# A change to a kernel

A Trainium2 kernel in raw Bass. Each change is traced through the code before it is run; then its result is given, and at the end why.

## The inputs

From the reference program:

~~~python
D_MODEL = 1024
BATCH = 1
SEQ = 1024
DEPTH = 1
HEAD_DIM = 64
N_Q_HEADS = 16
N_KV_HEADS = 4
Q_PER_KV = N_Q_HEADS // N_KV_HEADS
ATTN_WIDTH = N_Q_HEADS * HEAD_DIM
KV_WIDTH = N_KV_HEADS * HEAD_DIM
DILATED_PATTERNS = ((128, 1), (512, 4), (2048, 16))
ATTN_BLOCK = 128
ROPE_THETA = 10000.0
SSM_HEADS = 16
SSM_HEAD_DIM = 64
SSM_WIDTH = SSM_HEADS * SSM_HEAD_DIM
SSM_STATE = 128
SSM_GROUPS = 2
SSM_HEADS_PER_GROUP = SSM_HEADS // SSM_GROUPS
BC_WIDTH = SSM_GROUPS * SSM_STATE
CONV_WIDTH = 4
CONV_CHANNELS = SSM_WIDTH + 2 * BC_WIDTH
SSD_CHUNK = 128
DT_MIN = 0.001
DT_MAX = 0.1
A_INIT_MIN = 1.0
A_INIT_MAX = 16.0
MIX_WIDTH = ATTN_WIDTH + SSM_WIDTH
IN_SPLITS = (
    ATTN_WIDTH,
    ATTN_WIDTH + KV_WIDTH,
    ATTN_WIDTH + 2 * KV_WIDTH,
    ATTN_WIDTH + 2 * KV_WIDTH + CONV_CHANNELS,
    ATTN_WIDTH + 2 * KV_WIDTH + CONV_CHANNELS + SSM_WIDTH,
)
IN_PROJ_COLS = IN_SPLITS[-1] + SSM_HEADS
D_FF = 2816
MACARON_WEIGHT = 0.5
NORM_EPS = 1e-6
~~~

The reference program's inputs, by name, type and shape:

~~~text
x: float32 [1, 1024, 1024]
positions: int32 [1, 1024]
ffn1_pre_norm: float32 [1, 1024]
ffn1_w_gate: float32 [1, 1024, 2816]
ffn1_w_up: float32 [1, 1024, 2816]
ffn1_w_down: float32 [1, 2816, 1024]
ffn1_post_norm: float32 [1, 1024]
mix_pre_norm: float32 [1, 1024]
w_in: float32 [1, 1024, 4112]
conv_w: float32 [1, 4, 1536]
conv_b: float32 [1, 1536]
dt_bias: float32 [1, 16]
a_log: float32 [1, 16]
d_skip: float32 [1, 16]
ssm_norm: float32 [1, 1024]
w_out: float32 [1, 2048, 1024]
mix_post_norm: float32 [1, 1024]
ffn2_pre_norm: float32 [1, 1024]
ffn2_w_gate: float32 [1, 1024, 2816]
ffn2_w_up: float32 [1, 1024, 2816]
ffn2_w_down: float32 [1, 2816, 1024]
ffn2_post_norm: float32 [1, 1024]
~~~

## The kernel

This version passes the check below. Parts that the changes do not touch are left out, as marked.

~~~python
from contextlib import ExitStack
import numpy as np
import concourse.bass as bass
from concourse import mybir
F32 = mybir.dt.float32
FR = mybir.dt.float32r
I32 = mybir.dt.int32
ALU = mybir.AluOpType
ACT = mybir.ActivationFunctionType
P = 128
S = 1024
D = 1024
KT = D // P
HALF = 512
NH2 = S // HALF
FF = 2816
FT = FF // P
FG = FT // 2
HD = 64
HEADS = 16
KVH = 4
CH = S // P
# ... lines 23 to 29 left out
NORM_COLS = {"ffn1_pre": 0, "ffn1_post": 8, "mix_pre": 16, "mix_post": 24, "ffn2_pre": 32, "ffn2_post": 40}
CONVW, CONVB, SSMN, DSK, INVF, EPSC = 48, 96, 108, 116, 124, 125
NCOLS = 126
# ... lines 33 to 41 left out
def build(nc, a):
    with ExitStack() as ctx:
        sems = {}
        def sem(name):
            if name[:3] in ("f1_", "f2_"):
                name = "ff_" + name[3:]
            if name not in sems:
                sems[name] = ctx.enter_context(nc.semaphore(name))
            return sems[name]
        map_base = -(-nc.sbuf_base // 64) * 64
        def at(name, kb, shape, dt=F32):
            return nc.alloc_sbuf_tensor_at(name, shape, dt, offset=map_base + int(kb * KB))
        def wait(eng, name, value):
            if not isinstance(value, int) or value > 0:
                eng.wait_ge(sem(name), value + (FFN_COUNTS[name[3:]] if name[:3] == "f2_" else 0))
        nh = at("norm_hi", 0, [P, KT, S], FR)
        nl = at("norm_lo", 32, [P, KT, S], FR)
# ... lines 59 to 64 left out
        raww = at("raw_tile", 152, [P, KT, P])
        wh = at("tile_hi", 156, [P, 2, KT, P], FR)
        wl = at("tile_lo", 164, [P, 2, KT, P], FR)
# ... lines 68 to 75 left out
        rb = at("rstd_rows", 192, [P, S])
        cos = at("cos", 196, [P, S])
        sin = at("sin", 200, [P, S])
# ... lines 79 to 81 left out
        rot = at("rot", 205.5, [P, P])
        cols = at("cols", 206, [P, NCOLS])
        rc0 = at("rms_col", 206.5, [P, CH])
        rc = at("rstd_col", 206.53125, [P, CH])
        hcols = at("half_post_cols", 206.5625, [P, 48])
        ang = at("angle", 172, [P, S])
        turns = at("turns", 176, [P, S])
        qh = at("q_hi", 64, [P, 2, S], FR)
        ql = at("q_lo", 72, [P, 2, S], FR)
        kh = at("k_hi", 80, [P, S], FR)
        kl = at("k_lo", 84, [P, S], FR)
        vg = at("v_hi_lo", 88, [P, CH, 2, HD], FR)
        pe0 = at("probs_even", 92, [P, 4, 7 * P])
        pe1 = at("probs_odd", 106, [P, 4, 8 * P])
        pth = at("probs_t_hi", 122, [P, 2, 4, P], FR)
        ptl = at("probs_t_lo", 126, [P, 2, 4, P], FR)
        attg = at("att_group", 130, [P, 2, S])
        mask = at("mask", 138, [P, S])
        vall = at("v_all", 142, [P, CH, 256])
        dtr = at("dt_raw", 150, [P, CH, HEADS])
        nmax = at("neg_max", 150.5, [P, 8])
# ... lines 103 to 110 stand in the diff
        xbc = at("xbc", 64, [P, XBC_T, S])
        cv = at("conv_in", 112, [P, 2, S + 4])
        ct = at("conv_out", 121, [P, 2, S])
        zt = at("z_scaled", 129, [P, 2, S])
# ... lines 115 to 133 left out
        psum = ctx.enter_context(nc.psum_tensor("psum", [P, 8, 512], F32))
        def banks(b, n=1):
            return psum[:, b:b + n, :].rearrange("p b n -> p (b n)")
        x1 = nc.dram_tensor("x1_scratch", (KT, P, S), F32).ap()
# ... lines 138 to 140 left out
        cum = nc.dram_tensor("cum_scratch", (P, P), F32).ap()
        def past(t, name):
            per = {"in": 16 * KT // 2, "out": 16 * KT, "a_sq": 2 * KT, "a_sum": 2 * KT}.get(name, KT)
            return per * (int(t[1]) if name in ("hi", "lo", "sq", "sum") else int(t[1]) - 1)
        RSTD = {t: n + 1 for n, t in enumerate(
            ("t0_pre", "t1_post", "t1_pre", "gt0", "gt1", "t2_post", "t2_pre", "t3_post"))}
        def tile_of(ap, n):
            return ap[bass.ds(n, 1)].rearrange("a p ... -> (a p) ...") if not isinstance(n, int) else ap[n]
        block = ctx.enter_context(nc.Block())
        def rstd_pe_cols(pe, ready, value):
            pe.wait_ge(sem(ready), value)
            for c in range(CH):
                mm = pe.matmul(psum[:, 6, c:c + 1], sqs[:, c * P:(c + 1) * P], ones[:, 0:1], start=True, stop=True)
            mm.then_inc(sem("rstd_sum_cols"), 1)
        def rstd_act(act, t, n):
            act.wait_ge(sem("rstd_sum_cols"), RSTD[t])
            act.activation(rc0[:], psum[:, 6, 0:CH], ACT.Sqrt, bias=cols[:, EPSC:EPSC + 1], scale=1.0 / n)\
               .then_inc(sem("rstd_rms"), 1)
            act.wait_ge(sem("rstd_row_mm"), RSTD[t])
            act.copy(rb[:], banks(4, 2)).then_inc(sem("rstd_rb"), 1)
        def rstd_dve(v, t):
            v.wait_ge(sem("rstd_rms"), RSTD[t])
            v.reciprocal(rc[:], rc0[:]).then_inc(sem("rstd_rc"), 1)
            v.wait_ge(sem("rstd_rc"), RSTD[t])
            v.tensor_tensor(diag[:], ident[:].unsqueeze(1).to_broadcast([P, CH, P]),
                            rc[:].unsqueeze(2).to_broadcast([P, CH, P]), ALU.mult).then_inc(sem("rstd_diag"), 1)
        def rstd_pe_rows(pe, t):
            pe.wait_ge(sem("rstd_diag"), RSTD[t])
            for h in range(NH2):
                mm = pe.matmul(banks(4 + h), ones[:], diag[:, 4 * h:4 * h + 4, :].rearrange("p a b -> p (a b)"),
                               start=True, stop=True)
            mm.then_inc(sem("rstd_row_mm"), 1)
        def post_act(act, t, done, base):
            for h in range(NH2):
                for d in range(KT):
                    n = past(t, "a_sq") + h * KT + d
                    wait(act, done, base + h * KT + d + 1)
                    if h or d >= 4:
# ... lines 179 to 195 stand in the diff
                                       in1=nh[:, k, :].bitcast(F32), op0=ALU.mult, op1=ALU.subtract)\
                 .then_inc(sem("turn_lo"), 1)
            for k in range(KT):
                if post is not None:
                    v.wait_ge(sem("rstd_rb"), RSTD[t + "_post"])
                    v.tensor_tensor(acc[:, k, :], acc[:, k, :], rb[:], ALU.mult).then_inc(sem("turn_scaled"), 1)
                    v.wait_ge(sem(f"turn_in{k % 2}"), past(t, "in") + 16 * (k // 2 + 1))
                    v.wait_ge(sem("turn_scaled"), past(t, "scaled") + k + 1)
                    v.scalar_tensor_tensor(out=acc[:, k, :], in0=acc[:, k, :], scalar=post[:, k:k + 1],
# ... lines 205 to 213 stand in the diff
                else:
                    act.wait_ge(sem(f"x_in{k}"), 16)
                act.activation(nh[:, k, :], acc[:, k, :], ACT.Copy, scale=cols[:, pre + k:pre + k + 1])\
                   .then_inc(sem("turn_hi"), 1)
# ... lines 218 to 223 stand in the diff
                if k == 0:
                    g.tensor_copy(sqs[:], sq[:, 0, :]).then_inc(sem("turn_sum"), 1)
                else:
                    g.wait_ge(sem("turn_sum"), past(t, "sum") + k)
                    g.tensor_tensor(sqs[:], sqs[:], sq[:, k % 2, :], ALU.add).then_inc(sem("turn_sum"), 1)
        def ffn_sp(sp, p, wgu, wd, start):
            start(sp)
            sp.dma_start(rawg[:], wgu[0]).then_inc(sem(p + "_gu_in"), 16)
            sp.dma_start(raww[:], wd[0]).then_inc(sem(p + "_d_in"), 16)
# ... lines 233 to 237 left out
        def ffn_pe(pe, p, t):
# ... lines 239 to 243 left out
            def body(i, first):
                for s in range(2):
                    wait(pe, p + "_gu_lo", 2 * i + s + 1)
                    if first and s == 0:
                        for k in range(KT):
                            pe.wait_ge(sem("turn_lo"), past(t, "lo") + k + 1)
                            for h in range(NH2):
                                for m in range(2):
                                    mm = pair(2 * h + m, s, m, k, h)
# ... lines 253 to 267 left out
                        pe.wait_ge(sem("rstd_rb"), RSTD[t + "_pre"])
# ... lines 269 to 282 left out
        def down_dve(v, p, i, first, last=False, t=None, between=None):
# ... lines 284 to 308 left out
        def ffn_act(act, p, t, between):
            def gu_hi(j, s, used):
                wait(act, p + "_gu_in", 16 * j + 16)
                wait(act, p + "_gu_mm", used)
                act.copy(guh[:, s], rawg[:]).then_inc(sem(p + "_gu_hi"), 1)
            def d_hi(j, s, used):
                wait(act, p + "_d_in", 16 * j + 16)
                wait(act, p + "_down_mm", used)
                act.copy(wh[:, s], raww[:]).then_inc(sem(p + "_d_hi"), 1)
            def body(i, more):
                for s in range(2):
                    for h in range(NH2):
# ... lines 321 to 326 left out
                        act.copy(acth[:, s, h * HALF:(h + 1) * HALF], tu[:]).then_inc(sem(p + "_act_hi"), 1)
                    if more:
                        gu_hi(2 * i + 2 + s, s, 4 * i + 2 * s + 2)
# ... lines 330 to 339 stand in the diff
                body(i, True)
            body(FG - 1, False)
            yield
        def ffn_dve(v, p, t, t_next, between):
            def gu_lo(j, s):
                wait(v, p + "_gu_hi", j + 1)
                v.tensor_tensor(gul[:, s], rawg[:], guh[:, s].bitcast(F32), ALU.subtract).then_inc(sem(p + "_gu_lo"), 1)
            def d_lo(j, s):
                wait(v, p + "_d_hi", j + 1)
                v.tensor_tensor(wl[:, s], raww[:], wh[:, s].bitcast(F32), ALU.subtract).then_inc(sem(p + "_d_lo"), 1)
            def body(i, first, more):
                for s in range(2):
                    for h in range(NH2):
# ... lines 353 to 358 left out
                        v.tensor_tensor(tu[:], banks(2 * h + 1), rb[:, x], ALU.mult).then_inc(sem(p + "_up"), 1)
                        wait(v, p + "_up", u + 1)
                        wait(v, p + "_silu", u + 1)
                        v.tensor_tensor(tu[:], ts[:], tu[:], ALU.mult).then_inc(sem(p + "_prod"), 1)
                        wait(v, p + "_act_hi", u + 1)
                        v.tensor_tensor(actl[:, s, x], tu[:], acth[:, s, x].bitcast(F32), ALU.subtract)\
                         .then_inc(sem(p + "_act_lo"), 1)
                    if more and s == 0:
                        gu_lo(2 * i + 2, 0)
                down_dve(v, p, i, first, not more, t_next, (lambda: gu_lo(2 * i + 3, 1)) if more else None)
# ... lines 369 to 378 stand in the diff
            with v.Fori(1, FG - 1) as i:
                body(i, False, True)
            body(FG - 1, False, False)
            yield
        FFN_ACC = 16 * (FG - 1)
# ... lines 384 to 404 left out
        def proj_pe(pe, q, n, slot, bank, gate=None, free=None):
            pe.wait_ge(sem(q + "_w_lo"), n + 1)
            for h in range(NH2):
# ... lines 408 to 410 left out
                for k in range(KT):
                    if gate and h == 0:
                        pe.wait_ge(sem("turn_lo"), past(gate, "lo") + k + 1)
                    pe.matmul(banks(bank + h), wh[:, slot, k, :], nh[:, k, x], start=(k == 0), stop=False)
                    pe.matmul(banks(bank + h), wh[:, slot, k, :], nl[:, k, x], start=False, stop=False)
                    mm = pe.matmul(banks(bank + h), wl[:, slot, k, :], nh[:, k, x], start=False, stop=(k == KT - 1))
                mm.then_inc(sem(q + "_mm"), 1)
        def w_hi(act, q, n, slot, used):
            act.wait_ge(sem(q + "_w_in"), 16 * n + 16)
            wait(act, q + "_mm", used)
            act.copy(wh[:, slot], raww[:]).then_inc(sem(q + "_w_hi"), 1)
        def w_lo(v, q, n, slot):
            v.wait_ge(sem(q + "_w_hi"), n + 1)
            v.tensor_tensor(wl[:, slot], raww[:], wh[:, slot].bitcast(F32), ALU.subtract).then_inc(sem(q + "_w_lo"), 1)
        def w_sp(sp, q, src, count):
            sp.dma_start(raww[:], src[0]).then_inc(sem(q + "_w_in"), 16)
            with sp.Fori(1, count) as n:
# ... lines 428 to 485 stand in the diff
                    pe.matmul(o, qh[b:b + 64, hh // 2, q], kl[b:b + 64, ks], start=False, stop=False)
                    mm = pe.matmul(o, ql[b:b + 64, hh // 2, q], kh[b:b + 64, ks], start=False, stop=True)
                mm.then_inc(sem("at_score"), 1)
            def turn(i, j):
                n = NT * g + cnt(i, j)
                if j == 0:
                    pe.wait_ge(sem("at_norm"), 32 * g + 4 * i + 4)
                wait(pe, "at_t_lo", n - 1)
                for hh in range(4):
                    mm = pe.transpose(psum[:, 4 + cnt(i, j) % 2, hh * P:(hh + 1) * P],
                                      probs(i, hh)[:, j * P:(j + 1) * P], ident[:])
                mm.then_inc(sem("at_t_mm"), 1)
            def values(i, j):
                n = NT * g + cnt(i, j)
# ... lines 500 to 603 stand in the diff
                wait(v, "at_norm", n - 3)
                v.sem_inc(sem("at_softmax_go"), 1)
                v.wait_ge(sem("mask_in"), 16)
                v.tensor_tensor_reduce(probs(i, hh)[:, 0:w], banks(2 * (hh % 2), 2)[:, 0:w], mask[:, S - w:S],
                                       -1.0, 3.0e38, ALU.add, ALU.min, nmax[:, c:c + 1]).then_inc(sem("at_max"), 1)
            def recip(i, hh):
# ... lines 610 to 654 stand in the diff
                    wait(pe, "xz_read", 2 * n - 2)
                proj_pe(pe, "xz", n, s, 2 * s, None, free)
            pe.wait_ge(sem("at_max"), 32 * KVH)
# ... lines 658 to 712 left out
            v.wait_ge(sem("att_out"), 16 * KVH)
# ... lines 714 to 886 left out
                v.wait_ge(sem("rstd_rb"), RSTD[f"gt{g}"])
# ... lines 888 to 914 left out
            pe.wait_ge(sem("rstd_rb"), RSTD["gt0"])
# ... lines 916 to 964 left out
            pe.wait_ge(sem("rstd_rb"), RSTD["gt1"])
# ... lines 966 to 970 left out
        def _(sp):
            sp.dma_start(cols[:], a["cols"]).then_inc(sem("consts_in"), 16)
# ... lines 973 to 979 left out
            sp.dma_start(raww[:], a["d1"][0]).then_inc(sem("f1_d_in"), 16)
            sp.dma_start(sin[:].bitcast(I32), a["pos"]).then_inc(sem("pos_in"), 16)
            with sp.Fori(1, FT) as j:
                wait(sp, "f1_gu_lo", j)
                sp.dma_start(rawg[:], tile_of(a["gu1"], j)).then_inc(sem("f1_gu_in"), 16)
                wait(sp, "f1_d_lo", j)
# ... lines 986 to 1010 stand in the diff
            sp.dma_start(mixed[2 * KVH - 2:2 * KVH].rearrange("t p s -> p t s"), attg[:]).then_inc(sem("att_out"), 16)
            with sp.Fori(1, XBC_T) as n:
                sp.wait_ge(sem("xz_w_lo"), n)
                sp.dma_start(raww[:], tile_of(a["w_xz"], n)).then_inc(sem("xz_w_in"), 16)
            for n in range(Z_T):
                if XBC_T + n < XBC_T + Z_T:
                    sp.wait_ge(sem("xz_w_lo"), XBC_T + n)
                    sp.dma_start(raww[:], a["w_xz"][XBC_T + n]).then_inc(sem("xz_w_in"), 16)
# ... lines 1019 to 1029 left out
            def rows_in(c):
                src = cum[bass.ds(c * HEADS, HEADS)] if not isinstance(c, int) else cum[c * HEADS:(c + 1) * HEADS]
# ... lines 1032 to 1047 left out
            sp.wait_ge(sem("att_out"), 16 * KVH)
# ... lines 1049 to 1052 left out
            sp.wait_ge(sem("turn_out"), past("t2", "out"))
            turn_sp(sp, "t2", x1, x2)
            with sp.Fori(1, FT) as j:
                wait(sp, "f2_gu_lo", j)
                sp.dma_start(rawg[:], tile_of(a["gu2"], j)).then_inc(sem("f2_gu_in"), 16)
                wait(sp, "f2_d_lo", j)
                sp.dma_start(raww[:], tile_of(a["d2"], j)).then_inc(sem("f2_d_in"), 16)
            sp.wait_ge(sem("turn_out"), past("t3", "out"))
            turn_sp(sp, "t3", x2, a["out"])
            sp.wait_ge(sem("turn_out"), past("t3", "out") + 16 * KT)
        @block.tensor
        def _(pe):
            pe.wait_ge(sem("consts_in"), 16 * 5)
# ... lines 1066 to 1074 stand in the diff
            with pe.Fori(1, CH) as c:
                ssd_pe(pe, c)
            gate_pe(pe)
            out_pe(pe)
            rstd_pe_cols(pe, "turn_a_sum", past("t2", "a_sum") + 2 * KT)
            rstd_pe_rows(pe, "t2_post")
            ffn_pe(pe, "f2", "t2")
            rstd_pe_cols(pe, "turn_a_sum", past("t3", "a_sum") + 2 * KT)
            rstd_pe_rows(pe, "t3_post")
# ... lines 1084 to 1099 stand in the diff
            att_act(act, KVH - 1, False, False)
            xz_act(act)
            ssd_prep_act(act)
            ssd_act(act, 0)
            with act.Fori(1, CH) as c:
                ssd_act(act, c)
            gate_act(act)
# ... lines 1107 to 1115 stand in the diff
            rstd_act(act, "t3_post", D)
        @block.vector
        def _(v):
# ... lines 1119 to 1133 stand in the diff
            att_dve(v, KVH - 1, False, False)
            xz_dve(v)
            ssd_prep_dve(v)
            ssd_dve(v, 0)
            with v.Fori(1, CH) as c:
                ssd_dve(v, c)
            v.wait_ge(sem("sd_yt"), CH)
# ... lines 1141 to 1149 stand in the diff
            turn_dve(v, "t3", hcols[:, 40:48], None)
        @block.gpsimd
# ... lines 1152 to 1160 stand in the diff
            turn_pool(g, "t2")
def shape_constants():
    r = np.arange(P)
    ident = np.eye(P)
    tri = (r[:, None] <= r[None, :]) * 1.0
    rot = np.zeros((P, P))
# ... lines 1167 to 1226 left out
~~~

## The check

Each version is built for the chip and then run in the instruction-level simulator with its race detector on. The run must end, and the outputs must be finite and agree with the reference within bounds. A version can fail by a data race, a semaphore race, a deadlock, NaN or inf, wrong values, a read of memory that it has not written, or a refusal by the build. The simulator fills memory that was never written with NaN and refuses most reads of bytes that still belong to an earlier tile. The race detector takes semaphore waits and drains, with what follows from them, as order. Queue order serves between TensorE's matmuls and transposes, except in the row-tile case below; on another engine it does not order a compute instruction's write after an earlier compute instruction's read, whatever the distance. It also counts as data races, when nothing orders them, two engines on one PSUM bank and 32-partition quadrant, reads included; two matmuls from different row tiles of one tiling mode into one bank and quadrant; and two Pool instructions in which different Q7 cores both read or both write the same 16 partitions, the cores being counted from each operand's start partition. A wait on an engine's compute instruction covers its earlier compute instructions. Most reads of SBUF or PSUM bytes last written under another tensor's name are refused, padding included.

## Change 1, to the kernel above

~~~diff
--- before.py
+++ after.py
@@ -103,8 +103,8 @@
         den = at("denom", 150.53125, [P, 8])
         rden = at("denom_recip", 150.5625, [P, 8])
         qr = at("q_raw", 172, [P, S])
-        qt = at("q_rotated", 176, [P, S])
-        ovt = at("out_lo_part", 180, [64, HALF])
+        qn = at("q_k_next", 176, [P, 3, S])
+        ovt = at("out_lo_part", 188, [64, HALF])
         vraw = at("v_weights_raw", 92, [P, KT, 272])
         vwh = at("v_weights_hi", 101, [P, KT, 272], FR)
         vwl = at("v_weights_lo", 110, [P, KT, 272], FR)
@@ -179,17 +179,18 @@
                         act.wait_ge(sem("turn_a_sum"), n - 3)
                     act.activation(sqa[:, d % 4, :], acc[:, d, h * HALF:(h + 1) * HALF], ACT.Square)\
                        .then_inc(sem("turn_a_sq"), 1)
-        def turn_sp(sp, t, src, dst):
+        def turn_sp(sp, t, src, dst, after=lambda k: None):
             sp.wait_ge(sem("turn_a_sum"), past(t, "a_sum") + 2 * KT)
             for k in range(KT):
                 if k >= 2:
                     sp.wait_ge(sem("turn_x"), past(t, "x") + k - 1)
                     sp.dma_start(dst[k - 2], acc[:, k - 2, :]).then_inc(sem("turn_out"), 16)
                 sp.dma_start(xs[:, k % 2, :], src[k]).then_inc(sem(f"turn_in{k % 2}"), 16)
+                after(k)
             for k in range(KT - 2, KT):
                 sp.wait_ge(sem("turn_x"), past(t, "x") + k + 1)
                 sp.dma_start(dst[k], acc[:, k, :]).then_inc(sem("turn_out"), 16)
-        def turn_dve(v, t, post, pre):
+        def turn_dve(v, t, post, pre, after=lambda k: None):
             def lo(k):
                 v.wait_ge(sem("turn_hi"), past(t, "hi") + k + 1)
                 v.scalar_tensor_tensor(out=nl[:, k, :], in0=acc[:, k, :], scalar=cols[:, pre + k:pre + k + 1],
@@ -205,9 +206,11 @@
                                            in1=xs[:, k % 2, :], op0=ALU.mult, op1=ALU.add).then_inc(sem("turn_x"), 1)
                 if pre is not None and k >= 1:
                     lo(k - 1)
+                    after(k - 1)
             if pre is not None:
                 lo(KT - 1)
-        def turn_act(act, t, post, pre):
+                after(KT - 1)
+        def turn_act(act, t, post, pre, after=lambda k: None):
             for k in range(KT):
                 if post is not None:
                     act.wait_ge(sem("turn_x"), past(t, "x") + k + 1)
@@ -218,6 +221,7 @@
                 if k >= 2:
                     act.wait_ge(sem("turn_sum"), past(t, "sum") + k - 1)
                 act.activation(sq[:, k % 2, :], acc[:, k, :], ACT.Square).then_inc(sem("turn_sq"), 1)
+                after(k)
         def turn_pool(g, t):
             for k in range(KT):
                 g.wait_ge(sem("turn_sq"), past(t, "sq") + k + 1)
@@ -330,10 +334,8 @@
                 if more:
                     for s in range(2):
                         d_hi(2 * i + 2 + s, s, 16 * i + 16)
-            for s in range(2):
-                gu_hi(s, s, 0)
-                d_hi(s, s, 0)
-            yield
+            yield lambda k: {0: lambda: gu_hi(0, 0, 0), 5: lambda: d_hi(0, 0, 0), 6: lambda: gu_hi(1, 1, 0),
+                             7: lambda: d_hi(1, 1, 0)}.get(k, lambda: None)()
             body(0, True)
             between(act)
             with act.Fori(1, FG - 1) as i:
@@ -369,10 +371,8 @@
                 if more:
                     for s in range(2):
                         d_lo(2 * i + 2 + s, s)
-            for s in range(2):
-                gu_lo(s, s)
-                d_lo(s, s)
-            yield
+            yield lambda k: {0: lambda: gu_lo(0, 0), 5: lambda: d_lo(0, 0), 6: lambda: gu_lo(1, 1),
+                             7: lambda: d_lo(1, 1)}.get(k, lambda: None)()
             v.wait_ge(sem("rstd_rb"), RSTD[t + "_pre"])
             body(0, True, True)
             between(v)
@@ -428,58 +428,86 @@
                 sp.wait_ge(sem(q + "_w_lo"), n)
                 sp.dma_start(raww[:], tile_of(src, n)).then_inc(sem(q + "_w_in"), 16)
         NT = sum(i + 1 for i in range(CH))
+        PIECES_OF_UNIT = (2, 2, 2, 2, 1, 1, 0, 0)
         def cnt(i, j):
             return sum(x + 1 for x in range(i)) + j
-        def events(i):
-            half = (i + 1) // 2
-            nxt = [("score", i + 1, hh) for hh in range(4)] if i + 1 < CH else []
-            blocks = [("block", i, j) for j in range(i + 1)]
-            return nxt[:2] + blocks[:half] + nxt[2:] + blocks[half:]
+        def att_events(more):
+            ev = [("split",)] + [("score", 0, hh) for hh in range(4)]
+            if more:
+                ev += [("w", 0), ("piece", 0), ("w", 1), ("piece", 1)]
+            n = 2
+            for i in range(CH):
+                half = (i + 1) // 2
+                nxt = [("score", i + 1, hh) for hh in range(4)] if i + 1 < CH else []
+                unit = nxt[:2] + [("block", i, j) for j in range(half)] + nxt[2:] + [("block", i, j) for j in range(half, i + 1)]
+                if more:
+                    for x in range(PIECES_OF_UNIT[i]):
+                        unit.insert(min(2 + 3 * x, len(unit)), ("piece", n))
+                        if n == 2:
+                            unit.insert(min(4, len(unit)), ("w", 2))
+                        n += 1
+                ev += unit + [("end", i)]
+            return ev
+        FIRST_GROUP = ([("piece", n) for n in range(8)] + [("w", 2)]
+                       + [x for n in range(4) for x in (("v", 2 * n), ("piece", 8 + n), ("v", 2 * n + 1))])
         def probs(i, hh):
             return (pe1 if i % 2 else pe0)[:, hh, :]
-        def att_pe(pe, g, first):
-            for t in range(3):
-                def free(h, t=t):
-                    if t < 2:
-                        wait(pe, "at_max", 32 * g)
-                    else:
-                        wait(pe, "at_t_lo", NT * g)
-                proj_pe(pe, "at", 3 * g + t, t % 2, 2 * t, "t1" if first and t == 0 else None, free)
-                if first and t == 1:
-                    rstd_pe_cols(pe, "turn_sum", past("t1", "sum") + KT)
-                    rstd_pe_rows(pe, "t1_pre")
-                    pe.wait_ge(sem("rstd_rb"), RSTD["t1_pre"])
-            for t in range(3):
-                pe.wait_ge(sem("at_raw"), 6 * g + 2 * t + 2)
-                if t == 0:
-                    wait(pe, "at_ov_add", 16 * g)
-                    if first:
-                        pe.wait_ge(sem("rstd_rms"), RSTD["t1_pre"])
-                else:
-                    pe.wait_ge(sem("at_sin"), 3 * g + t)
-                for h in range(NH2):
-                    mm = pe.matmul(banks(6 + h), rot[:], qr[:, h * HALF:(h + 1) * HALF], start=True, stop=True)
-                mm.then_inc(sem("at_rot"), 1)
-            if first:
+        def piece_pe(pe, g, n, inc=1):
+            t, rotated, h = n // 4, n % 4 >= 2, n % 2
+            x = slice(h * HALF, (h + 1) * HALF)
+            wait(pe, "pj_read", 12 * g + n)
+            if rotated:
+                mm = pe.matmul(banks(7), rot[:], qr[:, x], start=True, stop=True)
+            else:
+                pe.wait_ge(sem("at_w_lo"), 3 * g + t + 1)
+                for k in range(KT):
+                    pe.matmul(banks(7), wh[:, t % 2, k, :], nh[:, k, x], start=(k == 0), stop=False)
+                    pe.matmul(banks(7), wh[:, t % 2, k, :], nl[:, k, x], start=False, stop=False)
+                    mm = pe.matmul(banks(7), wl[:, t % 2, k, :], nh[:, k, x], start=False, stop=(k == KT - 1))
+            mm.then_inc(sem("pj_mm"), inc)
+        def first_group_pe(pe):
+            pe.wait_ge(sem("at_w_lo"), 2)
+            for k in range(KT):
+                pe.wait_ge(sem("turn_lo"), past("t1", "lo") + k + 1)
+                for t in range(2):
+                    for h in range(NH2):
+                        x = slice(h * HALF, (h + 1) * HALF)
+                        o = banks(2 * t + h)
+                        pe.matmul(o, wh[:, t, k, :], nh[:, k, x], start=(k == 0), stop=False)
+                        pe.matmul(o, wh[:, t, k, :], nl[:, k, x], start=False, stop=False)
+                        mm = pe.matmul(o, wl[:, t, k, :], nh[:, k, x], start=False, stop=(k == KT - 1))
+            mm.then_inc(sem("pj_mm"), 2)
+            rstd_pe_cols(pe, "turn_sum", past("t1", "sum") + KT)
+            rstd_pe_rows(pe, "t1_pre")
+            for e in FIRST_GROUP:
+                if e[0] == "v":
+                    v_pe(pe, e[1])
+                elif e[0] == "piece" and e[1] not in (0, 1, 4, 5):
+                    piece_pe(pe, 0, e[1], 3 if e[1] == 3 else 1)
+        def v_pe(pe, c):
+            if c == 0:
                 pe.wait_ge(sem("v_w_lo"), 1)
-                for c in range(CH):
-                    if c >= 4:
-                        pe.wait_ge(sem("v_read"), 2 * (c - 3))
-                    x = slice(c * P, (c + 1) * P)
-                    for k in range(KT):
-                        o = psum[:, c % 4, 0:272]
-                        pe.matmul(o, nh[:, k, x], vwh[:, k, :], start=(k == 0), stop=False)
-                        pe.matmul(o, nh[:, k, x], vwl[:, k, :], start=False, stop=False)
-                        mm = pe.matmul(o, nl[:, k, x], vwh[:, k, :], start=False, stop=(k == KT - 1))
-                    mm.then_inc(sem("v_mm"), 1)
+                pe.wait_ge(sem("rstd_rb"), RSTD["t1_pre"])
+            if c >= 2:
+                pe.wait_ge(sem("v_read"), 2 * (c - 1))
+            x = slice(c * P, (c + 1) * P)
+            o = psum[:, 4 + c % 2, 0:272]
+            for k in range(KT):
+                pe.matmul(o, nh[:, k, x], vwh[:, k, :], start=(k == 0), stop=False)
+                pe.matmul(o, nh[:, k, x], vwl[:, k, :], start=False, stop=False)
+                mm = pe.matmul(o, nl[:, k, x], vwh[:, k, :], start=False, stop=(k == KT - 1))
+            mm.then_inc(sem("v_mm"), 1)
+        def att_pe(pe, g, first, more):
             def score(i, hh):
                 n = 32 * g + 4 * i + hh
-                if first and i == 0 and hh < 2:
-                    pe.wait_ge(sem("v_read"), 2 * CH)
+                if i == 0 and hh == 0:
+                    pe.wait_ge(sem("at_qk_lo"), 3 * g + 3)
+                    if first:
+                        pe.wait_ge(sem("v_read"), 2 * CH)
                 wait(pe, "at_max", n - 1)
                 b, w = 64 * (hh % 2), (i + 1) * P
                 for c in range(0, w, 512):
-                    o = psum[:, 2 * (n % 2 if isinstance(n, int) else hh % 2) + c // 512, 0:min(512, w - c)]
+                    o = psum[:, 2 * (hh % 2) + c // 512, 0:min(512, w - c)]
                     q = slice(i * P, (i + 1) * P)
                     ks = slice(c, min(c + 512, w))
                     pe.matmul(o, qh[b:b + 64, hh // 2, q], kh[b:b + 64, ks], start=True, stop=False)
@@ -500,104 +528,113 @@
                 s = cnt(i, j) % 2
                 pe.wait_ge(sem("at_t_lo"), n + 1)
                 if j == 0:
-                    wait(pe, "at_ov_add", 2 * (8 * g + i - 1))
+                    wait(pe, "at_ov_add", 2 * (8 * g + i))
                     pe.wait_ge(sem("at_v_lo"), g + 1)
-                pe.matmul(banks(6 + i % 2), vg[:, j].rearrange("p a d -> p (a d)"),
-                          pth[:, s].rearrange("p a d -> p (a d)"), start=(j == 0), stop=False)
-                pe.matmul(banks(6 + i % 2), vg[:, j].rearrange("p a d -> p (a d)"),
-                          ptl[:, s].rearrange("p a d -> p (a d)"), start=False, stop=(j == i))\
+                v_hl = vg[:, j].rearrange("p a d -> p (a d)")
+                pe.matmul(banks(6), v_hl, pth[:, s].rearrange("p a d -> p (a d)"), start=(j == 0), stop=False)
+                pe.matmul(banks(6), v_hl, ptl[:, s].rearrange("p a d -> p (a d)"), start=False, stop=(j == i))\
                   .then_inc(sem("at_pv"), 1)
-            pe.wait_ge(sem("at_qk_lo"), 3 * g + 3)
-            for hh in range(4):
-                score(0, hh)
             last = None
-            for i in range(CH):
-                for kind, x, y in events(i):
-                    if kind == "score":
-                        score(x, y)
-                    else:
-                        turn(x, y)
-                        if last:
-                            values(*last)
-                        last = (x, y)
+            for e in att_events(more):
+                if e[0] == "score":
+                    score(e[1], e[2])
+                elif e[0] == "piece":
+                    piece_pe(pe, g + 1, e[1])
+                elif e[0] == "block":
+                    turn(e[1], e[2])
+                    if last:
+                        values(*last)
+                    last = e[1:]
             values(*last)
+        def att_w_hi(act, g, t):
+            used = 12 * g + 2 if t == 2 else 12 * (g - 1) + (10 if t == 0 else 6)
+            act.wait_ge(sem("at_w_in"), 16 * (3 * g + t) + 16)
+            wait(act, "pj_mm", used)
+            act.copy(wh[:, t % 2], raww[:]).then_inc(sem("at_w_hi"), 1)
+        def first_group_act(act):
+            act.wait_ge(sem("v_in"), 16)
+            act.copy(vwh[:], vraw[:]).then_inc(sem("v_w_hi"), 1)
+            att_w_hi(act, 0, 2)
         def att_act(act, g, first, more):
-            w_hi(act, "at", 3 * g + 2, 0, 6 * g + 2)
-            if first:
-                rstd_act(act, "t1_pre", D)
-                act.wait_ge(sem("v_in"), 16)
-                act.copy(vwh[:], vraw[:]).then_inc(sem("v_w_hi"), 1)
-            for t in range(3):
-                act.wait_ge(sem("at_sum"), 3 * g + t + 1)
-                o = qh[:, t, :] if t < 2 else kh[:]
-                act.copy(o, qt[:]).then_inc(sem("at_qk_hi"), 1)
-            if more:
-                w_hi(act, "at", 3 * g + 3, 0, 6 * g + 6)
-                w_hi(act, "at", 3 * g + 4, 1, 6 * g + 6)
-            if first:
-                act.wait_ge(sem("v_read"), 2 * CH)
-            wait(act, "at_pv", NT * g)
-            act.copy(vg[:, :, 0, :], vall[:, :, bass.ds(g * HD, HD)]).then_inc(sem("at_v_hi"), 1)
             def soft(i, hh):
                 n, c = 32 * g + 4 * i + hh, 4 * (i % 2) + hh
                 act.wait_ge(sem("at_max"), n + 1)
                 pr = probs(i, hh)[:, 0:(i + 1) * P]
                 act.activation(pr, pr, ACT.Exp, bias=nmax[:, c:c + 1], scale=-1.0, accum_out=den[:, c:c + 1])\
                    .then_inc(sem("at_exp"), 1)
-            for hh in range(4):
-                soft(0, hh)
-            for i in range(CH):
-                for kind, x, y in events(i):
-                    if kind == "score":
-                        soft(x, y)
-                    else:
-                        n, s = NT * g + cnt(x, y), cnt(x, y) % 2
-                        act.wait_ge(sem("at_t_mm"), n + 1)
-                        wait(act, "at_pv", n - 1)
-                        act.copy(pth[:, s].rearrange("p a d -> p (a d)"), banks(4 + s)).then_inc(sem("at_t_hi"), 1)
-                act.wait_ge(sem("at_pv"), NT * g + cnt(i, i) + 1)
-                wait(act, "at_ov_add", 2 * (8 * g + i))
-                act.copy(ovt[:], psum[64:128, 6 + i % 2, :]).then_inc(sem("at_ov_lo"), 1)
+            for e in att_events(more):
+                if e[0] == "split":
+                    act.wait_ge(sem("at_sum"), 6 * g + 6)
+                    wait(act, "at_score", 32 * g)
+                    if first:
+                        act.wait_ge(sem("turn_out"), past("t2", "out"))
+                    for t in (2, 0, 1):
+                        act.copy(qh[:, t, :] if t < 2 else kh[:], qn[:, t, :]).then_inc(sem("at_qk_hi"), 1)
+                    if first:
+                        act.wait_ge(sem("v_read"), 2 * CH)
+                    wait(act, "at_pv", NT * g)
+                    act.copy(vg[:, :, 0, :], vall[:, :, bass.ds(g * HD, HD)]).then_inc(sem("at_v_hi"), 1)
+                elif e[0] == "score":
+                    soft(e[1], e[2])
+                elif e[0] == "w":
+                    att_w_hi(act, g + 1, e[1])
+                elif e[0] == "block":
+                    n, s = NT * g + cnt(*e[1:]), cnt(*e[1:]) % 2
+                    act.wait_ge(sem("at_t_mm"), n + 1)
+                    wait(act, "at_pv", n - 1)
+                    act.copy(pth[:, s].rearrange("p a d -> p (a d)"), banks(4 + s)).then_inc(sem("at_t_hi"), 1)
+                elif e[0] == "end":
+                    i = e[1]
+                    if i:
+                        unit_end_act(act, g, i - 1)
+            unit_end_act(act, g, CH - 1)
+        def unit_end_act(act, g, i):
+            act.wait_ge(sem("at_pv"), NT * g + cnt(i, i) + 1)
+            wait(act, "at_ov_add", 2 * (8 * g + i))
+            act.copy(ovt[:], psum[64:128, 6, :]).then_inc(sem("at_ov_lo"), 1)
+        def unit_end_dve(v, g, i):
+            v.wait_ge(sem("at_ov_lo"), 8 * g + i + 1)
+            if i == 0:
+                wait(v, "att_out", 16 * g)
+            for par in range(2):
+                ov = psum[0:64, 6, :].rearrange("p (t a q) -> p t a q", t=2, a=2)[:, :, par, :]
+                tv = ovt[:].rearrange("p (t a q) -> p t a q", t=2, a=2)[:, :, par, :]
+                v.tensor_tensor(attg[64 * par:64 * par + 64, :, i * P:(i + 1) * P], ov, tv, ALU.add)\
+                 .then_inc(sem("at_ov_add"), 1)
+        def piece_dve(v, g, n, bank=7):
+            t, rotated, h = n // 4, n % 4 >= 2, n % 2
+            x = slice(h * HALF, (h + 1) * HALF)
+            m = 2 * (3 * g + t)
+            v.wait_ge(sem("pj_mm"), 12 * g + n + 1)
+            if rotated:
+                v.wait_ge(sem("at_cos"), m + h + 1)
+                v.tensor_tensor(qr[:, x], banks(bank), sin[:, x], ALU.mult).then_inc(sem("pj_read"), 1)
+                v.wait_ge(sem("pj_read"), 12 * g + n + 1)
+                v.tensor_tensor(qn[:, t, x], qn[:, t, x], qr[:, x], ALU.add).then_inc(sem("at_sum"), 1)
+            else:
+                wait(v, "at_sum", m)
+                v.scalar_tensor_tensor(out=qr[:, x], in0=banks(bank), scalar=0.125 if t < 2 else 1.0,
+                                       in1=rb[:, x], op0=ALU.mult, op1=ALU.mult).then_inc(sem("pj_read"), 1)
+        def first_group_dve(v):
+            rstd_dve(v, "t1_pre")
+            v.wait_ge(sem("v_w_hi"), 1)
+            v.tensor_tensor(vwl[:], vraw[:], vwh[:].bitcast(F32), ALU.subtract).then_inc(sem("v_w_lo"), 1)
+            v.wait_ge(sem("rstd_rb"), RSTD["t1_pre"])
+            for e in FIRST_GROUP:
+                if e[0] == "w":
+                    w_lo(v, "at", 2, 0)
+                elif e[0] == "piece":
+                    n = e[1]
+                    piece_dve(v, 0, n, {0: 0, 1: 1, 4: 2, 5: 3}.get(n, 7))
+                else:
+                    c = e[1]
+                    v.wait_ge(sem("v_mm"), c + 1)
+                    o = psum[:, 4 + c % 2, :]
+                    v.tensor_scalar(vall[:, c, :], o[:, 0:256], rc[:, c:c + 1], None, ALU.mult)\
+                     .then_inc(sem("v_read"), 1)
+                    v.tensor_scalar(dtr[:, c, :], o[:, 256:272], rc[:, c:c + 1], None, ALU.mult)\
+                     .then_inc(sem("v_read"), 1)
         def att_dve(v, g, first, more):
-            w_lo(v, "at", 3 * g + 2, 0)
-            if first:
-                rstd_dve(v, "t1_pre")
-                v.wait_ge(sem("rstd_rb"), RSTD["t1_pre"])
-            for t in range(3):
-                n = 3 * g + t
-                for h in range(NH2):
-                    x = slice(h * HALF, (h + 1) * HALF)
-                    v.wait_ge(sem("at_mm"), 2 * n + h + 1)
-                    wait(v, "at_rot", n)
-                    wait(v, "at_sum", n)
-                    v.scalar_tensor_tensor(out=qr[:, x], in0=banks(2 * t + h), scalar=0.125 if t < 2 else 1.0,
-                                           in1=rb[:, x], op0=ALU.mult, op1=ALU.mult).then_inc(sem("at_raw"), 1)
-                v.wait_ge(sem("at_raw"), 2 * n + 2)
-                wait(v, "at_qk_lo", n)
-                v.tensor_tensor(qt[:], qr[:], cos[:], ALU.mult).then_inc(sem("at_cos"), 1)
-                v.wait_ge(sem("at_rot"), n + 1)
-                v.wait_ge(sem("at_cos"), n + 1)
-                v.tensor_tensor(qr[:], banks(6, 2), sin[:], ALU.mult).then_inc(sem("at_sin"), 1)
-                v.wait_ge(sem("at_sin"), n + 1)
-                v.tensor_tensor(qt[:], qt[:], qr[:], ALU.add).then_inc(sem("at_sum"), 1)
-                v.wait_ge(sem("at_qk_hi"), n + 1)
-                ho, lo = (qh[:, t, :], ql[:, t, :]) if t < 2 else (kh[:], kl[:])
-                v.tensor_tensor(lo, qt[:], ho.bitcast(F32), ALU.subtract).then_inc(sem("at_qk_lo"), 1)
-            if first:
-                v.wait_ge(sem("v_w_hi"), 1)
-                v.tensor_tensor(vwl[:], vraw[:], vwh[:].bitcast(F32), ALU.subtract).then_inc(sem("v_w_lo"), 1)
-                for c in range(CH):
-                    v.wait_ge(sem("v_mm"), c + 1)
-                    v.tensor_scalar(vall[:, c, :], psum[:, c % 4, 0:256], rc[:, c:c + 1], None, ALU.mult)\
-                     .then_inc(sem("v_read"), 1)
-                    v.tensor_scalar(dtr[:, c, :], psum[:, c % 4, 256:272], rc[:, c:c + 1], None, ALU.mult)\
-                     .then_inc(sem("v_read"), 1)
-            if more:
-                w_lo(v, "at", 3 * g + 3, 0)
-                w_lo(v, "at", 3 * g + 4, 1)
-            v.wait_ge(sem("at_v_hi"), g + 1)
-            v.tensor_tensor(vg[:, :, 1, :], vall[:, :, bass.ds(g * HD, HD)], vg[:, :, 0, :].bitcast(F32), ALU.subtract)\
-             .then_inc(sem("at_v_lo"), 1)
             def soft(i, hh):
                 n, c, w = 32 * g + 4 * i + hh, 4 * (i % 2) + hh, (i + 1) * P
                 v.wait_ge(sem("at_score"), n + 1)
@@ -610,45 +647,56 @@
                 n, c = 32 * g + 4 * i + hh, 4 * (i % 2) + hh
                 v.wait_ge(sem("at_exp"), n + 1)
                 v.reciprocal(rden[:, c:c + 1], den[:, c:c + 1]).then_inc(sem("at_rden"), 1)
-            for hh in range(4):
-                soft(0, hh)
-            for hh in range(4):
-                recip(0, hh)
-            for i in range(CH):
-                todo = []
-                for kind, x, y in events(i):
-                    if kind == "score":
-                        soft(x, y)
-                        todo.append((x, y))
-                    else:
-                        for z in todo:
-                            recip(*z)
-                        todo = []
-                        n, s = NT * g + cnt(x, y), cnt(x, y) % 2
-                        v.wait_ge(sem("at_t_hi"), n + 1)
-                        v.tensor_tensor(ptl[:, s].rearrange("p a d -> p (a d)"), banks(4 + s),
-                                        pth[:, s].rearrange("p a d -> p (a d)").bitcast(F32), ALU.subtract)\
-                         .then_inc(sem("at_t_lo"), 1)
-                for z in todo:
-                    recip(*z)
-                v.wait_ge(sem("at_ov_lo"), 8 * g + i + 1)
-                if i == 0:
-                    wait(v, "att_out", 16 * g)
-                for par in range(2):
-                    ov = psum[0:64, 6 + i % 2, :].rearrange("p (t a q) -> p t a q", t=2, a=2)[:, :, par, :]
-                    tv = ovt[:].rearrange("p (t a q) -> p t a q", t=2, a=2)[:, :, par, :]
-                    v.tensor_tensor(attg[64 * par:64 * par + 64, :, i * P:(i + 1) * P], ov, tv, ALU.add)\
-                     .then_inc(sem("at_ov_add"), 1)
-        def att_pool(gp, g):
+            todo = []
+            for e in att_events(more):
+                if e[0] == "score":
+                    soft(e[1], e[2])
+                    todo.append(e[1:])
+                    continue
+                if e[0] != "w":
+                    for z in todo:
+                        recip(*z)
+                    todo = []
+                if e[0] == "split":
+                    for m, t in enumerate((2, 0, 1)):
+                        v.wait_ge(sem("at_qk_hi"), 3 * g + m + 1)
+                        ho, lo = (qh[:, t, :], ql[:, t, :]) if t < 2 else (kh[:], kl[:])
+                        v.tensor_tensor(lo, qn[:, t, :], ho.bitcast(F32), ALU.subtract).then_inc(sem("at_qk_lo"), 1)
+                    v.wait_ge(sem("at_v_hi"), g + 1)
+                    v.tensor_tensor(vg[:, :, 1, :], vall[:, :, bass.ds(g * HD, HD)], vg[:, :, 0, :].bitcast(F32),
+                                    ALU.subtract).then_inc(sem("at_v_lo"), 1)
+                elif e[0] == "w":
+                    w_lo(v, "at", 3 * (g + 1) + e[1], e[1] % 2)
+                elif e[0] == "piece":
+                    piece_dve(v, g + 1, e[1])
+                elif e[0] == "block":
+                    n, s = NT * g + cnt(*e[1:]), cnt(*e[1:]) % 2
+                    v.wait_ge(sem("at_t_hi"), n + 1)
+                    v.tensor_tensor(ptl[:, s].rearrange("p a d -> p (a d)"), banks(4 + s),
+                                    pth[:, s].rearrange("p a d -> p (a d)").bitcast(F32), ALU.subtract)\
+                     .then_inc(sem("at_t_lo"), 1)
+                elif e[0] == "end" and e[1]:
+                    unit_end_dve(v, g, e[1] - 1)
+            unit_end_dve(v, g, CH - 1)
+        def piece_pool(gp, g, n):
+            t, h = n // 4, n % 2
+            if n % 4 < 2:
+                x = slice(h * HALF, (h + 1) * HALF)
+                gp.wait_ge(sem("pj_read"), 12 * g + n + 1)
+                wait(gp, "at_qk_lo", 3 * g)
+                gp.tensor_tensor(qn[:, t, x], qr[:, x], cos[:, x], ALU.mult).then_inc(sem("at_cos"), 1)
+        def att_pool(gp, g, more):
             def norm(i, hh):
                 n, c = 32 * g + 4 * i + hh, 4 * (i % 2) + hh
                 gp.wait_ge(sem("at_rden"), n + 1)
                 gp.sem_inc(sem("at_norm_go"), 1)
                 pr = probs(i, hh)[:, 0:(i + 1) * P]
                 gp.tensor_scalar(pr, pr, rden[:, c:c + 1], 1.0, ALU.mult, ALU.mult).then_inc(sem("at_norm"), 1)
-            for i in range(CH):
-                for hh in range(4):
-                    norm(i, hh)
+            for e in att_events(more):
+                if e[0] == "score":
+                    norm(e[1], e[2])
+                elif e[0] == "piece":
+                    piece_pool(gp, g + 1, e[1])
         def xz_pe(pe):
             def tile(n, s):
                 def free(h):
@@ -986,25 +1034,21 @@
                 sp.dma_start(raww[:], tile_of(a["d1"], j)).then_inc(sem("f1_d_in"), 16)
             wait(sp, "f1_d_lo", FT)
             sp.dma_start(raww[:], a["w_att"][0]).then_inc(sem("at_w_in"), 16)
-            turn_sp(sp, "t1", a["x"], x1)
-            wait(sp, "f1_gu_mm", 4 * FG)
+            turn_sp(sp, "t1", a["x"], x1, lambda k: sp.dma_start(raww[:], a["w_att"][1])
+                    .then_inc(sem("at_w_in"), 16) if k == 3 else None)
             sp.wait_ge(sem("turn_out"), past("t2", "out"))
             sp.wait_ge(sem("turn_lo"), past("t2", "lo"))
             sp.wait_ge(sem("turn_sq"), past("t2", "sq"))
             sp.dma_start(vraw[:], a["w_v"]).then_inc(sem("v_in"), 16)
             sp.dma_start(mask[:], a["mask"]).then_inc(sem("mask_in"), 16)
-            sp.wait_ge(sem("at_w_lo"), 1)
-            sp.dma_start(raww[:], a["w_att"][1]).then_inc(sem("at_w_in"), 16)
             sp.wait_ge(sem("at_w_lo"), 2)
             sp.dma_start(raww[:], a["w_att"][2]).then_inc(sem("at_w_in"), 16)
             with sp.Fori(0, KVH - 1) as g:
-                for t in range(2):
+                for t in range(3):
                     sp.wait_ge(sem("at_w_lo"), 3 * g + 3 + t)
                     sp.dma_start(raww[:], tile_of(a["w_att"], 3 * g + 3 + t)).then_inc(sem("at_w_in"), 16)
                 sp.wait_ge(sem("at_ov_add"), 16 * g + 16)
                 sp.dma_start(mixed[bass.ds(2 * g, 2)].rearrange("t p s -> p t s"), attg[:]).then_inc(sem("att_out"), 16)
-                sp.wait_ge(sem("at_w_lo"), 3 * g + 5)
-                sp.dma_start(raww[:], tile_of(a["w_att"], 3 * g + 5)).then_inc(sem("at_w_in"), 16)
             sp.wait_ge(sem("at_w_lo"), 3 * KVH)
             sp.dma_start(raww[:], a["w_xz"][0]).then_inc(sem("xz_w_in"), 16)
             sp.wait_ge(sem("at_ov_add"), 16 * KVH)
@@ -1066,9 +1110,11 @@
             ffn_pe(pe, "f1", "t0")
             rstd_pe_cols(pe, "turn_a_sum", past("t1", "a_sum") + 2 * KT)
             rstd_pe_rows(pe, "t1_post")
-            att_pe(pe, 0, True)
-            with pe.Fori(1, KVH) as g:
-                att_pe(pe, g, False)
+            first_group_pe(pe)
+            att_pe(pe, 0, True, True)
+            with pe.Fori(1, KVH - 1) as g:
+                att_pe(pe, g, False, True)
+            att_pe(pe, KVH - 1, False, False)
             xz_pe(pe)
             ssd_prep_pe(pe)
             ssd_pe(pe, 0)
@@ -1084,16 +1130,15 @@
         @block.scalar
         def _(act):
             act.wait_ge(sem("consts_in"), 16 * 5)
-            turn_act(act, "t0", None, NORM_COLS["ffn1_pre"])
             f = ffn_act(act, "f1", "t0", rope_tables_act)
-            next(f)
+            turn_act(act, "t0", None, NORM_COLS["ffn1_pre"], next(f))
             rstd_act(act, "t0_pre", D)
             next(f)
             post_act(act, "t1", "f1_acc", FFN_ACC)
             rstd_act(act, "t1_post", D)
-            turn_act(act, "t1", True, NORM_COLS["mix_pre"])
-            w_hi(act, "at", 0, 0, 0)
-            w_hi(act, "at", 1, 1, 0)
+            turn_act(act, "t1", True, NORM_COLS["mix_pre"], lambda k: att_w_hi(act, 0, k) if k < 2 else None)
+            rstd_act(act, "t1_pre", D)
+            first_group_act(act)
             att_act(act, 0, True, True)
             with act.Fori(1, KVH - 1) as g:
                 att_act(act, g, False, True)
@@ -1107,9 +1152,8 @@
             out_act(act)
             post_act(act, "t2", "wo_acc", WO_ACC)
             rstd_act(act, "t2_post", D)
-            turn_act(act, "t2", True, NORM_COLS["ffn2_pre"])
             f = ffn_act(act, "f2", "t2", lambda act: None)
-            next(f)
+            turn_act(act, "t2", True, NORM_COLS["ffn2_pre"], next(f))
             rstd_act(act, "t2_pre", D)
             next(f)
             post_act(act, "t3", "f2_acc", FFN_ACC)
@@ -1119,15 +1163,13 @@
             v.wait_ge(sem("consts_in"), 16 * 5)
             v.tensor_scalar(hcols[:], cols[:, 0:48], 0.5, None, ALU.mult).then_inc(sem("half_cols"), 1)
             v.wait_ge(sem("half_cols"), 1)
-            turn_dve(v, "t0", None, NORM_COLS["ffn1_pre"])
             f = ffn_dve(v, "f1", "t0", "t1", rope_tables_dve)
-            next(f)
+            turn_dve(v, "t0", None, NORM_COLS["ffn1_pre"], next(f))
             rstd_dve(v, "t0_pre")
             next(f)
             rstd_dve(v, "t1_post")
-            turn_dve(v, "t1", hcols[:, 8:16], NORM_COLS["mix_pre"])
-            w_lo(v, "at", 0, 0)
-            w_lo(v, "at", 1, 1)
+            turn_dve(v, "t1", hcols[:, 8:16], NORM_COLS["mix_pre"], lambda k: w_lo(v, "at", k, k) if k < 2 else None)
+            first_group_dve(v)
             att_dve(v, 0, True, True)
             with v.Fori(1, KVH - 1) as g:
                 att_dve(v, g, False, True)
@@ -1141,9 +1183,8 @@
             gate_dve(v)
             out_dve(v)
             rstd_dve(v, "t2_post")
-            turn_dve(v, "t2", cols[:, 24:32], NORM_COLS["ffn2_pre"])
             f = ffn_dve(v, "f2", "t2", "t3", lambda v: None)
-            next(f)
+            turn_dve(v, "t2", cols[:, 24:32], NORM_COLS["ffn2_pre"], next(f))
             rstd_dve(v, "t2_pre")
             next(f)
             rstd_dve(v, "t3_post")
@@ -1152,9 +1193,12 @@
         def _(g):
             turn_pool(g, "t0")
             turn_pool(g, "t1")
-            att_pool(g, 0)
-            with g.Fori(1, KVH) as i:
-                att_pool(g, i)
+            for n in range(12):
+                piece_pool(g, 0, n)
+            att_pool(g, 0, True)
+            with g.Fori(1, KVH - 1) as i:
+                att_pool(g, i, True)
+            att_pool(g, KVH - 1, False)
             ssd_pool(g, 0)
             with g.Fori(1, CH) as c:
                 ssd_pool(g, c)
~~~

### Trace

1. The diff, hunk by hunk.
 - Buffers: `qt` (176, 4 KiB) becomes `qn` (176, [P,3,S], 12 KiB, to 188); `ovt` moves from 180 to 188 (2 KiB, to 190).
 - `turn_sp/dve/act` gain `after(k)`; the FFN prologues yield lambdas run at k = 0, 5, 6, 7.
 - The attention event list is rewritten. Projections become pieces in bank 7 (in the first group, pieces 0, 1, 4 and 5 in banks 0 to 3), with semaphores `pj_mm`, `pj_read`, `at_cos`, `at_sum`. Values use bank 6 only. V uses banks 4 and 5.
 - Pool takes the cos product. SP weight loads are reordered.
 - Each engine's main program is rewired, and the last group is peeled.

2. Space. `qn` covers 176–188 and `ovt` 188–190; `rb` starts at 192. `acc`, `xs`, `sq`, `sqs` and `diag` are in left-out lines. `raww` is 152–156, `wh` 156–164, `wl` 164–172, `qr` 172–176. The old code waited on `turn_out`, `turn_lo` and `turn_sq` at the end of t1 before loading `vraw` at 92, so `acc` plausibly lies in 64–96 or beyond. The addresses of `sqs`, `xs` and `diag` are not printed.

3. FFN prologue. ACT order in t0 is nh[0], sq[0], gu_hi(0), and later d_hi(0) at k=5, gu_hi(1) at 6, d_hi(1) at 7. DVE runs `after(k-1)` after `lo(k-1)`: gu_lo(0) after lo(0), d_lo(0) after lo(5), gu_lo(1) after lo(6), d_lo(1) after lo(7). SP needs `f1_gu_lo` 1 before load 1, and gu_lo(0) needs gu_hi 1, already issued by ACT at k=0. SP's second gu load comes in `Fori(1, FT)` after `gu_lo >= 1`, then waits `d_lo >= 1`. No cycle appears for t0.

4. Does t2 deadlock, since the f2 loads from tile 1 on begin after `turn_sp(t2)`? The SP loop waits `f2_gu_lo` j after turn_sp ends. `ffn_sp` is left out of use here; the visible code gives `turn_sp(sp, "t2", x1, x2)`, then the Fori. ACT at k=0 waits `f2_gu_in` 16, which needs gu2[0] to have been issued before turn_sp; lines 1049 to 1052 are left out. turn_sp waits `turn_x` k-1, which DVE supplies; DVE's gu_lo(0) waits on ACT. If gu2[0] and d2[0] are issued in `ffn_sp`-like code before line 1053, this closes. Since line 1054 follows directly with a Fori from 1, the tile-0 loads must precede turn_sp, in the hidden lines. The second gu tile is wanted by gu_hi(1) at k=6 in ACT. SP issues it only after turn_sp finishes, and turn_sp waits for `turn_x` up to KT.

5. Follow that. DVE with post not None runs, for k=7: scaled, turn_x 8, then lo(6), after(6)=gu_lo(1). `turn_x` 8 is issued before after(6), and the earlier after(5)=d_lo(0) comes in iteration 6 after turn_x 7. d_lo(0) needs d_hi(0) at ACT k=5, which needs turn_x 6 and `f2_d_in` 16, both available. turn_x 8 has no need of gu_lo(1). SP then finishes, and its Fori j=1 waits gu_lo 1, issues gu 1, waits d_lo 1, issues d 1. ACT k=6 gu_hi(1) waits for it. DVE lo(6) needs turn_hi 7, issued by ACT before that. ACT at k=7 then continues. That placement at 6 and 7 is exactly what avoids the cycle.

6. t1 loads. SP loads w_att[0], then turn_sp(t1) with w_att[1] into `raww` after k=3. Is there a wait on `at_w_lo` 1 before overwriting `raww`? The removed line `sp.wait_ge(sem("at_w_lo"), 1)` has gone. Before after(3), SP waits at k=3 on `turn_x` past+2, that is turn_x for k=0 and 1. DVE order: turn_x 1 (k=0); k=1: turn_x 2, lo(0), after(0)=w_lo(0); k=2: turn_x 3, and so on. At k=3 the value is k-1 = 2, so turn_x 2, issued before w_lo(0).

7. Does any other wait order it? SP's xs load for k=3 waits only `turn_x` 2. `turn_x` 2 comes from DVE's second scalar_tensor_tensor, which precedes `w_lo(v,"at",0,0)` on the DVE. The reader of `raww` in ACT is att_w_hi(0) at ACT k=0, waiting turn_x 1. Does anything earlier than turn_x 2 wait on it? DVE k=1 waits `turn_in1`, `turn_scaled`: no. Thus neither ACT's `act.copy(wh[:, 0], raww[:])` nor DVE's `tensor_tensor(wl[:, 0], raww[:], ...)` is ordered before the DMA writing `raww`. Recheck of past("t1","x"): per is KT, t[1]=1, name "x" gives KT*(1-1)=0, so the wait is `turn_x` >= 0+k-1 = 2 at k=3. The store it guards is dst[1], acc[:,1]. Confirmed: two increments.

8. Could the left-out part hold a wait? `turn_sp` is printed whole, and the lambda holds only the `dma_start`. The `turn_in` waits belong to the DVE. `turn_sp`'s first wait, `turn_a_sum`, precedes all t1 work. So the DMA of w_att[1] may write `raww` while at_w_hi 1 or at_w_lo 1 still read. By time, the DVE finishes turn_x 2 then needs lo(0) and w_lo(0), while SP waits only turn_x 2 and issues two DMAs before this one. The race detector judges by waits, so the race exists on every schedule.

9. The same DMA also shares `at_w_in` with w_att[0]. `turn_x` 2 implies nothing about att_w_hi(0)'s wait on `at_w_in`. The Trainium skill's page on DMA says two in-flight DMAs on one semaphore let a wait of 16 be met by the second's increments. That would need load 0 to be still in flight when load 1 is issued.

10. Is it still in flight then? Load 0 is issued before turn_sp, whose first wait is `turn_a_sum` 2*KT. That wait may be satisfied late, with two column turns after it, so load 0 normally lands long before. The unordered reads of `raww` by ACT and DVE stand in any event.

11. Remaining places. Bank 7 handshake: piece n waits `pj_read` 12g+n; the rotated piece overwrites after its raw read; qr[x] is rewritten at rotated read, while Pool's cos product reads qr, closed by `at_cos` m+h+1. PE piece 2 reads qr, written at pj_read 1 for h=0; `pj_read` n=2 covers it. DVE overwriting qr after PE's rot read is closed by `pj_mm`. First group: pj_mm gets 2, piece 2 one, piece 3 three (total 6), piece 6 then 7. Counts agree. at_w_hi for t=2 waits pj_mm 2. The `ovt` and bank 6 reuse is closed by `at_ov_add` 2*(8g+i); unit_end runs after the next unit's blocks, yet PE's values(i+1,0) waits at_ov_add of unit i.

12. That last point needs a run. ACT's unit_end(i-1) is executed at ("end", i), after every block of unit i. PE at unit i: turn(i,0), values(i-1,last), turn(i,1), values(i,0) waits `at_ov_add` 2(8g+i), which needs unit_end i-1. ACT block (i,2) waits `at_t_mm` for turn(i,2), which PE issues after values(i,0). For i=2: ACT must pass block (2,2) before unit_end(1). PE issues turn(2,0), values(1,1), turn(2,1), values(2,0), which waits at_ov_add for unit 1, 2(8g+2). turn(2,2) is not issued. ACT sits on `at_t_mm` n+1 for block (2,2), so unit_end_act(1) never runs.

13. Check the count: the wait value is 2*(8g+i) = 4 at g=0, i=2; units 0 and 1 give 4 increments. Unit 1's come only from unit_end_dve(1), at ("end",2). The ("end", i) event is appended after the whole `unit`, whose list for i holds the blocks of i. For i=1: blocks (1,0),(1,1): turn(1,0), values(0,0), turn(1,1), values(1,0) waits 2, from unit_end(0) at ("end",1), after ACT's block (1,1), which has turn(1,1). It passes. For i=2 PE, ACT and DVE wait in a ring: certain on every schedule.

14. Forecast. Two faults stand: the unordered `raww` overwrite in t1 and the ring at unit 2 of group 0. Execution reaches the t1 turn before any attention unit, and the detector would report the `raww` access there, before the ring closes. The race is independent of timing because no wait links load 1 to the reads of load 0. The ring is the later one. The likeliest first failure is a data race.

Verdict before the run: it fails with a data race (chance of passing: 3 in 100).

### Result

The version failed with a data race.

~~~text
RaceCondition: Single-core race (core 0)
WRITE(raw_tile_57) without proper synchronization with prior op READ(raw_tile_57) which is DVE instruction #441, but this WRITE is only synchronized with DVE instructions through #439. The current op is SDMA packets on HWDGE queue of SP (qSPDynamicHW) engines 0,1,2,3,4,5,6,7,8,9,10,11,12,13,14,15 (#65 on engine 0).
Prior Instruction I-7016 : DVE TensorTensor wait:S[at_w_hi]>=1 out=[dt.float32r@tile_lo_59_set:[[2048, 128], [1, 1024]]] in=[dt.float32@raw_tile_57_set:[[1024, 128], [1, 1024]], dt.float32@tile_hi_58_set:[[2048, 128], [1, 1024]]] op=AluOpType.subtract  update:S[at_w_lo]++1
Current Instruction I-187 :  SP DMACopy out=[dt.float32@raw_tile_57_set:[[1024, 128], [1, 1024]]] in=[dt.float32@in_w_att_set+131072:[[1024, 128], [1, 1024]]] queue=qSPDynamicHW mode=Copy oob_is_err=True cce_op=AluOpType.bypass single_packet=False ant_dge_precooked=True  update:S[at_w_in]+=16
~~~

## Trying a fix

Steps 6 to 8 found this: SP's `w_att[1]` copy, I-187, overwrites `raw_tile` ordered only through DVE #439, while DVE #441, I-7016, still reads it. SP must wait for `at_w_lo` 1. The ring of steps 12 and 13 and a last-group recip cycle need mending too.

~~~diff
--- before.py
+++ after.py
@@ -433,5 +433,5 @@
             return sum(x + 1 for x in range(i)) + j
         def att_events(more):
-            ev = [("split",)] + [("score", 0, hh) for hh in range(4)]
+            ev = [("split",)] + [("score", 0, hh) for hh in range(4)] + [("recip",)]
             if more:
                 ev += [("w", 0), ("piece", 0), ("w", 1), ("piece", 1)]
@@ -447,5 +447,6 @@
                             unit.insert(min(4, len(unit)), ("w", 2))
                         n += 1
-                ev += unit + [("end", i)]
+                unit.insert(unit.index(("block", i, min(i, 1))) + 1, ("end", i))
+                ev += unit
             return ev
         FIRST_GROUP = ([("piece", n) for n in range(8)] + [("w", 2)]
@@ -1035,6 +1036,9 @@
             wait(sp, "f1_d_lo", FT)
             sp.dma_start(raww[:], a["w_att"][0]).then_inc(sem("at_w_in"), 16)
-            turn_sp(sp, "t1", a["x"], x1, lambda k: sp.dma_start(raww[:], a["w_att"][1])
-                    .then_inc(sem("at_w_in"), 16) if k == 3 else None)
+            def load_second(k):
+                if k == 3:
+                    sp.wait_ge(sem("at_w_lo"), 1)
+                    sp.dma_start(raww[:], a["w_att"][1]).then_inc(sem("at_w_in"), 16)
+            turn_sp(sp, "t1", a["x"], x1, load_second)
             sp.wait_ge(sem("turn_out"), past("t2", "out"))
             sp.wait_ge(sem("turn_lo"), past("t2", "lo"))
~~~

`at_w_lo` 1 covers both readers and load 0; DVE reaches it after `turn_x` 2, so no cycle. `end` after block (i, 1) lets `values(i, 0)` get its `at_ov_add`. Without pieces, eight scores ran before any recip, so soft(1, 0) awaited `at_norm` 32g+1 forever; the `recip` event makes DVE flush, and other engines ignore it. Counts stay unchanged. Left-out buffers under `qn`, and users of removed semaphores, remain the main risk. Chance of passing: 66 in 100.

The patched version passed the check.

The pass confirms the three hunks together; none ran alone, nor did the patched version run on a chip. It cures the race and gives up only the issue of load 1, and of SP's later turn copies, before `at_w_lo` 1. The forecast's "eight scores ran before any recip" is false: eight are listed, but DVE passes four `soft` calls and stops at the fifth, `soft(1, 0)`, waiting for `at_norm` 97.

## Why change 1 failed

The rule that decides is in the code and the check: engines are ordered only through semaphores, as the Trainium skill's big-picture page says. Before the change, `sp.wait_ge(sem("at_w_lo"), 1)` stood in front of the second load. It covers DVE's read, the ACT copy on whose `at_w_hi` that read waits, and through it the arrival of load 0.

On a chip the low part can be computed from the next tile's weights. The harm is real, though not run there.

The two cycles follow another rule: an engine may not wait for work that can start only after work which the engine itself lists behind that wait, whether directly or through other engines. A partner's wait for work that the engine lists earlier does no harm. The old kernel ran each unit's end after its own blocks and alternated bank 6 with bank 7. It also ran the four `recip(0, hh)` before unit 0.

The trace in hindsight. Steps 6 and 7 decided it, by the count of `turn_x` against the place of `w_lo`.

Steps 4 and 5 rested on left-out lines for the first f2 loads. Step 2's place for `acc` was a guess.

The failing run stopped at the race, so it does not settle the ring of steps 12 and 13. By the code it holds in the failing version; it was not reported by a run. The patched version does not have it.

The trace missed a third fault, also never reported by a run. In group 3, no event between the scores of units 0 and 1 flushes `todo`. `soft(1, 0)` then waits for `at_norm` 100 - 3 = 97, while DVE still holds back `recip(0, 0)`.

To carry over. When a prefetch into a single staging buffer moves into another loop, check that the waits in front of the prefetch on the issuing engine cover every reader of the old tile, directly or by what follows from them. A wait for an increment does not cover a reader that stands after it on its engine.
